# A change to a kernel

A Trainium2 kernel in Tile. Each change is traced through the code before it is run; then its result is given, and at the end why.

## The inputs

From the reference program:

~~~python
D_MODEL = 1024
BATCH = 1
SEQ = 1024
DEPTH = 2
CTX_LEN = 256
GRID_W = 64
N_MIXERS = 3
MIXER_POOL = 0
MIXER_ATTN = 1
MIXER_RET = 2
POOL_WINDOWS = (2, 4, 8, 16)
POOL_GROUP = D_MODEL // 4
ATTN_HEADS = 8
ATTN_KV_HEADS = 2
ATTN_HEAD_DIM = D_MODEL // ATTN_HEADS
ATTN_GROUP = ATTN_HEADS // ATTN_KV_HEADS
Q_BLOCK = 128
ROPE_THETA = 10000.0
RET_HEADS = 4
RET_DK = D_MODEL // RET_HEADS
RET_DV = 2 * D_MODEL // RET_HEADS
RET_CHUNK = 128
D_FF = 2816
CONV_WIDTH = 3
EPS = 1e-6
kernel_name = 'hybrid_pool_gqa_retention_convffn_dit'
_drawn_inputs = setup_inputs
def setup_inputs(seed: int = 0) -> dict:
    key = jax.random.key(seed)
    ks = jax.random.split(key, 22)
    n_pool, n_attn, n_ret = _layer_counts()
    d = D_MODEL
    def nrm(k, shape):
        return jax.random.normal(k, shape, jnp.float32)
    def w(k, shape, fan_in, gain=1.0):
        return nrm(k, shape) * (gain * fan_in ** -0.5)
    def ones_noise(k, shape):
        return 1.0 + 0.05 * nrm(k, shape)
    decay_base = jnp.asarray(np.log(2.0 ** (5 + np.arange(RET_HEADS)) - 1.0).astype(np.float32))
    return {
        'x': nrm(ks[0], (BATCH, SEQ, d)),
        'c': nrm(ks[1], (BATCH, d)),
        'ctx': nrm(ks[2], (BATCH, CTX_LEN, d)),
        'c_ctx': nrm(ks[3], (d,)),
        'ada_w': w(ks[4], (DEPTH, d, 6 * d), d, 0.5),
        'ada_b': 0.01 * nrm(ks[5], (DEPTH, 6 * d)),
        'norm_w': ones_noise(ks[6], (DEPTH, 2, d)),
        'pool_w': w(ks[7], (n_pool, 4, POOL_GROUP, POOL_GROUP), POOL_GROUP),
        'pool_b': 0.01 * nrm(ks[8], (n_pool, d)),
        'pool_scale': ones_noise(ks[9], (n_pool, d)),
        'attn_w_qkv': w(ks[10], (n_attn, d, (ATTN_HEADS + 2 * ATTN_KV_HEADS) * ATTN_HEAD_DIM), d),
        'attn_q_gain': ones_noise(ks[11], (n_attn, ATTN_HEAD_DIM)),
        'attn_k_gain': ones_noise(ks[12], (n_attn, ATTN_HEAD_DIM)),
        'attn_w_o': w(ks[13], (n_attn, ATTN_HEADS * ATTN_HEAD_DIM, d), ATTN_HEADS * ATTN_HEAD_DIM),
        'ret_w_in': w(ks[14], (n_ret, d, 2 * RET_HEADS * RET_DK + 2 * RET_HEADS * RET_DV), d),
        'ret_decay_logit': decay_base[None, None, :] + 0.1 * nrm(ks[15], (n_ret, 2, RET_HEADS)),
        'ret_gn_w': ones_noise(ks[16], (n_ret, RET_HEADS * RET_DV)),
        'ret_w_out': w(ks[17], (n_ret, RET_HEADS * RET_DV, d), RET_HEADS * RET_DV),
        'ffn_w_up': w(ks[18], (DEPTH, d, 2 * D_FF), d),
        'ffn_conv_w': w(ks[19], (DEPTH, CONV_WIDTH, 2 * D_FF), CONV_WIDTH),
        'ffn_conv_b': 0.01 * nrm(ks[20], (DEPTH, 2 * D_FF)),
        'ffn_w_down': w(ks[21], (DEPTH, D_FF, d), D_FF),
    }
def setup_inputs(seed=0):
    import zlib
    import numpy as np
    out = dict(_drawn_inputs(seed))
    spreads = {}
    factors = {'ctx': 8.0,
     'c_ctx': 3.441,
     'ada_b': 3.839,
     'pool_b': 8.0,
     'pool_scale': 3.914,
     'attn_q_gain': 8.0,
     'attn_k_gain': 8.0,
     'ffn_conv_b': 8.0}
    for name, (base, spread) in spreads.items():
        noise = np.random.default_rng([zlib.crc32(name.encode()), seed]).standard_normal(out[name].shape)
        drawn = base * np.exp(spread * noise) if base else spread * noise
        out[name] = __import__('jax').numpy.asarray(drawn.astype(out[name].dtype))
    for name, factor in factors.items():
        out[name] = (out[name] * factor).astype(out[name].dtype)
    return out
~~~

## The kernel

This version passes the check below. Parts that the changes do not touch are left out, as marked.

~~~python
from contextlib import ExitStack
import numpy as np
import concourse.bass as bass
import concourse.tile as tile
from concourse import mybir
from concourse.masks import make_identity
from concourse._compat import with_exitstack
F32 = mybir.dt.float32
F32R = mybir.dt.float32r
AF = mybir.ActivationFunctionType
ALU = mybir.AluOpType
AX = mybir.AxisListType
PSUM = bass.MemoryType.PSUM
DRAM = bass.MemoryType.DRAM
P = 128
D = 1024
KT = D // P
LAT = 1024
CTX = 256
TOK = LAT + CTX
NT = TOK // P
NLT = LAT // P
# ... lines 23 to 28 left out
GRID_W = 64
ROPE_THETA = 10000.0
WINDOWS = (2, 4, 8, 16)
SEGS = ((0, LAT), (LAT, CTX))
HEAP = 216
TM = 176
CH0 = ((0, 512), (512, 512), (1024, 256))
BAND = sum(P + w - 1 for w in WINDOWS)
# ... lines 37 to 41 left out
def _rope_table():
    pos = np.arange(LAT)
    axis = HD // 2
    inv = np.float32(ROPE_THETA) ** (-np.arange(0, axis, 2, dtype=np.float32) / np.float32(axis))
    row = (pos // GRID_W).astype(np.float32)[:, None] * inv
    col = (pos % GRID_W).astype(np.float32)[:, None] * inv
    t = np.concatenate([np.cos(row), np.cos(col), np.sin(row), np.sin(col)], axis=1)
    return np.ascontiguousarray(t.astype(np.float32))
def _band_table():
    t = np.zeros((P, BAND + EDGE), np.float32)
    p = np.arange(P)[:, None]
    o = BAND
    for g, w in enumerate(WINDOWS):
# ... lines 55 to 66 left out
def backbone(ctx: ExitStack, tc: tile.TileContext, io, out: bass.AP, dbg=None):
    nc = tc.nc
    x_in = io["x"].rearrange("b s d -> (b s) d")
    ctx_in = io["ctx"].rearrange("b s d -> (b s) d")
    ada_w = io["ada_w"]
    dram = ctx.enter_context(tc.tile_pool(name="dram", bufs=1, space=DRAM))
    x2_d = dram.tile([LAT, D], F32, name="x2_d")
    row_d = dram.tile([4, D], F32, name="row_d")
    nc.alloc_sbuf_tensor("arena", [P, HEAP * 256], F32)
    arena0 = nc.sbuf_base - HEAP * 1024
    cp = ctx.enter_context(tc.tile_pool(name="const", bufs=1))
    pp = ctx.enter_context(tc.tile_pool(name="psum", bufs=1, space=PSUM))
    ident = cp.tile([P, P], F32, name="ident")
    ones = cp.tile([P, 2, 32], F32, name="ones")
    c_t = cp.tile([P, KT, 32], F32, name="c_t")
    cols = cp.tile([P, 160], F32, name="cols")
    conv = [cp.tile([P, 4, 2 * NJ], F32, name=f"conv{l}") for l in range(2)]
    gain = cp.tile([P, 2, HD], F32, name="gain")
    mod = cp.tile([P, 2, 6, 2, KT], F32, name="mod")
    zs = cp.tile([P, KT, 2], F32, name="zs")
    mixa = cp.tile([P, 2, KT], F32, name="mixa")
    mixb = cp.tile([P, 2, KT], F32, name="mixb")
    st = cp.tile([P, 4, 16], F32, name="st")
    hs = cp.tile([P, 4, 4, 8], F32, name="hs")
    stt = cp.tile([P, 8, 4], F32, name="stt")
    placed = {}
    psum = pp.tile([P, 8 * 512], F32, name="psum")
    def at(kb, *shape, r=False):
        n, o = int(np.prod(shape)), int(round(kb * 1024))
        key = o, n, r
        if key not in placed:
            placed[key] = nc.alloc_sbuf_tensor_at(
                f"a{o}_{n}{'r' if r else ''}", [P, n], F32R if r else F32, offset=arena0 + o).ap()
        v = placed[key]
        if len(shape) == 2:
            v = v.rearrange("p (a b) -> p a b", b=shape[1])
        elif len(shape) == 3:
            v = v.rearrange("p (a b c) -> p a b c", b=shape[1], c=shape[2])
        return v
    class Ring:
        def __init__(self, items):
            self.items, self.n = list(items), 0
        def __call__(self):
            self.n += 1
            return self.items[(self.n - 1) % len(self.items)]
    def bank(b):
        return psum[:, b * 512 : (b + 1) * 512]
    tm_lat, tm_ctx = at(TM, NLT, D), at(TM + 4 * NLT, NT - NLT, D)
# ... lines 115 to 119 left out
    make_identity(nc, ident)
# ... lines 121 to 124 left out
    def split(hi, lo, src, lo_eng=None):
        nc.scalar.copy(hi, src)
        (lo_eng or nc.gpsimd).tensor_tensor(out=lo, in0=src, in1=hi.bitcast(F32), op=ALU.subtract)
    def mm3(ps, lh, ll, rh, rl, first, last):
        nc.tensor.matmul(ps, lh, rh, start=first, stop=False)
        nc.tensor.matmul(ps, lh, rl, start=False, stop=False)
        nc.tensor.matmul(ps, ll, rh, start=False, stop=last)
    def rstd_a(ss, n_mean, m, r):
        nc.vector.tensor_scalar(out=m, in0=ss, scalar1=1.0 / n_mean, scalar2=EPS, op0=ALU.mult, op1=ALU.add)
        nc.scalar.activation(r, m, AF.Sqrt)
    def rstd_b(m, r, t):
        nc.vector.reciprocal(r, r)
        nc.vector.scalar_tensor_tensor(out=t, in0=m, scalar=-0.5, in1=r, op0=ALU.mult, op1=ALU.mult)
        nc.vector.tensor_tensor(out=t, in0=t, in1=r, op=ALU.mult)
        nc.vector.scalar_tensor_tensor(out=r, in0=t, scalar=1.5, in1=r, op0=ALU.add, op1=ALU.mult)
    def rstd_from(ss, n_mean, m, r, t):
        rstd_a(ss, n_mean, m, r)
        rstd_b(m, r, t)
    ctx.enter_context(tc.manual_schedule())
    todo = []
    def on(t, *fns):
        for fn in fns:
# ... lines 147 to 170 stand in the diff
        nc.sync.dma_start(tm(i), src)
        if i == 2:
            nc.sync.dma_start(bands[0], io["band"][:, 0:BAND])
            nc.sync.dma_start(edges, io["band"][:, BAND : BAND + EDGE])
        if i == 4:
            nc.sync.dma_start(rcc[0:8], io["c"].rearrange("b (k p) -> (b k) p", p=P))
            nc.sync.dma_start(rcc[8:16], io["c_ctx"].rearrange("(k p) -> k p", p=P))
    def rows_load():
        nc.sync.dma_start(r0[0:48], ada_b_rows(io, 0))
        nc.sync.dma_start(r0[48:80], io["norm_w"].rearrange("l s (k p) -> (l s k) p", p=P))
        nc.sync.dma_start(r0[80:88], io["pool_b"].rearrange("l (k p) -> (l k) p", p=P))
        nc.sync.dma_start(r0[88:96], io["pool_scale"].rearrange("l (k p) -> (l k) p", p=P))
    def rows_load2():
        nc.sync.dma_start(r1[0:48], ada_b_rows(io, 1))
        for l in range(2):
            nc.sync.dma_start(rc[2 * l][0:88], io["ffn_conv_w"][l, 0:2].rearrange("t (k p) -> (t k) p", p=P))
            nc.sync.dma_start(rc[2 * l + 1][0:44], io["ffn_conv_w"][l, 2].rearrange("(k p) -> k p", p=P))
            nc.sync.dma_start(rc[2 * l + 1][44:88], io["ffn_conv_b"][l].rearrange("(k p) -> k p", p=P))
        nc.sync.dma_start(gain[:, 0], io["attn_q_gain"].partition_broadcast(P).rearrange("p a b -> p (a b)"))
        nc.sync.dma_start(gain[:, 1], io["attn_k_gain"].partition_broadcast(P).rearrange("p a b -> p (a b)"))
    loads, loaded, used = [], {}, set()
    units0 = (1, 2, 0, 4, 3, 5)
    tenant = {}
    def queue(key, kb, fn):
        loads.append((tenant.get(kb), fn))
        tenant[kb] = key
    def pump(key=None):
        used.add(key)
        while loads and loads[0][0] in used:
            loads.pop(0)[1]()
    def queue_ada(n, kb):
        def fn():
# ... lines 203 to 212 stand in the diff
            nc.sync.dma_start(pwr[:, g], io["pool_w"][0, g].rearrange("(k p) c -> p k c", p=P))
    adab = [cols[:, 16:64], cols[:, 112:160]]
    normw = cols[:, 64:96].rearrange("p (l s k) -> p l s k", l=2, s=2)
    poolb = cols[:, 96:104]
    poolscale = cols[:, 104:112]
    def rows_in(src, a, b):
        pt, n = one(), b - a
        nc.tensor.transpose(pt[:, 0:n], src[0:n], ident[0:n, 0:n])
        nc.vector.tensor_copy(cols[:, a:b], pt[:, 0:n])
    def silu_c():
        nc.scalar.activation(c_t[:, :, 0], cols[:, 0:8], AF.Silu)
        nc.scalar.activation(c_t[:, :, 1], cols[:, 8:16], AF.Silu)
    def rows_in2():
        pt = bank(6)
        nc.tensor.transpose(pt[:, 0:48], r1[0:48], ident[0:48, 0:48])
        nc.vector.tensor_copy(cols[:, 112:160], pt[:, 0:48])
        for l in range(2):
            pt = bank(6)
            nc.tensor.transpose(pt[:, 0:88], rc[2 * l][0:88], ident[0:88, 0:88])
            nc.tensor.transpose(pt[:, 88:176], rc[2 * l + 1][0:88], ident[0:88, 0:88])
            nc.vector.tensor_copy(conv[l], pt[:, 0:176].rearrange("p (t k) -> p t k", t=4))
    def to_row(src, n, r, ps, stg):
        nc.tensor.transpose(ps[0 : n * KT, 0:P], src, ident)
        nc.vector.tensor_copy(stg[0 : n * KT], ps[0 : n * KT, 0:P])
        nc.sync.dma_start(row_d[r : r + n].rearrange("s (k p) -> (s k) p", p=P), stg[0 : n * KT])
    def row_in(dst, r):
        nc.sync.dma_start(dst, row_d[r : r + 1].partition_broadcast(P).rearrange("p a b -> p (a b)"))
    def ada_mm(n):
        wt, k, ps = loaded.pop(n), n % KT, bank(7)[:, 0:256]
        for j in range(4):
            nc.tensor.matmul(
# ... lines 244 to 252 stand in the diff
        bias = adab[0][:, u * 8 : u * 8 + 8].rearrange("p (j b) -> p b j", b=2)
        for s in range(2):
            nc.vector.tensor_tensor(
                out=mod[:, 0, u, s].rearrange("p (j b) -> p b j", b=2), in0=ptv[:, :, :, s], in1=bias, op=ALU.add)
    def scale_cols(l, sub, streams):
        for s in range(streams):
            m = mod[:, l, 3 * sub + 1, s]
            nc.vector.scalar_tensor_tensor(
                out=m, in0=m, scalar=1.0, in1=normw[:, l, sub], op0=ALU.add, op1=ALU.mult)
    ss, mm_, rs, tt_ = (st[:, q, 0:NT] for q in range(4))
    def square(i, out_, on_act):
        if on_act:
            nc.scalar.activation(out_, tm(i), AF.Square, accum_out=ss[:, i : i + 1])
        else:
            nc.vector.scalar_tensor_tensor(
                out=out_, in0=tm(i), scalar=1.0, in1=tm(i), op0=ALU.mult, op1=ALU.mult, accum_out=ss[:, i : i + 1])
# ... lines 269 to 274 stand in the diff
            for g, w in enumerate(WINDOWS):
                n = w // 2 if v == 1 else w // 2 - 1
                q = BOFF[g] + (w // 2 - 1 if v == 1 else P)
                if n:
                    nc.gpsimd.tensor_copy(bands[v][:, q : q + n], edges[:, o : o + n])
                o += n
    def scale_band(i):
        v = 1 if i in (0, NLT) else 2 if i in (NLT - 1, NT - 1) else 0
        nc.vector.tensor_scalar(out=scaled[i], in0=bands[v], scalar1=rs[:, i : i + 1], scalar2=1.0,
                                op0=ALU.mult, op1=ALU.mult)
    def window(kt, o, n):
        g = kt // 2
        w = WINDOWS[g]
        so, sn = next((a, m) for a, m in SEGS if a <= o < a + m)
        tiles = list(range(o // P, (o + n) // P))
        tiles += [i for i in (tiles[0] - 1, tiles[-1] + 1) if so <= i * P < so + sn]
        parts = []
        for i in tiles:
            first = i * P - w // 2 + 1
            a, b = max(first, o), min(i * P + P + w // 2, o + n)
            if a < b:
                parts.append((i, a, b, BOFF[g] - first))
        ps = one()
        nc.tensor.matmul(ps[:, 0:n], zero[:, 0:P], zero[:, 0:n], start=True, stop=False)
        for q, (i, a, b, sh) in enumerate(parts):
            nc.tensor.matmul(ps[:, a - o : b - o], tm(i, kt * P, (kt + 1) * P), scaled[i][:, a + sh : b + sh],
                             start=False, stop=q == len(parts) - 1)
        hi, lo = (d[:, o : o + n] for d in dts[kt])
        split(hi, lo, ps[:, 0:n], nc.vector)
    def fold_scale(s, kt):
        g, b = divmod(kt, 2)
        hi, lo, a = pwl[s][0][:, g, b], pwl[s][1][:, g, b], mod[:, 0, 1, s, kt : kt + 1]
# ... lines 307 to 324 stand in the diff
        for g in range(4):
            for b in range(2):
                hi, lo = (d[:, i * P : (i + 1) * P] for d in dts[2 * g + b])
                mm3(ps[:, g * 256 : (g + 1) * 256], hi, lo, pwl[s][0][:, g, b], pwl[s][1][:, g, b], b == 0, b == 1)
        mixps[i] = ps
    mixps = {}
    def mix_out(i, eng):
# ... lines 332 to 338 stand in the diff
                k2 = slice(2 * g, 2 * g + 2)
# ... lines 340 to 345 stand in the diff
                for b in range(2):
                    nc.tensor.matmul(ps[:, 2 * k : 2 * k + 2], pwr[:, g, b, oc * P : (oc + 1) * P], zs[:, 2 * g + b],
                                     start=b == 0, stop=b == 1)
        psv = ps[:, 0 : 2 * KT].rearrange("p (k s) -> p k s", s=2)
# ... lines 350 to 356 stand in the diff
        square(i, xh2[i], True)
# ... lines 358 to 406 stand in the diff
            on(77, lambda i=i: norm2(i))
    on(75, lambda: rstd_of(0, 4))
    h2 = {0: (at(0, KT, 512, r=True), at(16, KT, 512, r=True)),
          512: (at(32, KT, 512, r=True), at(48, KT, 512, r=True)),
          LAT: (at(64, KT, CTX, r=True), at(72, KT, CTX, r=True))}
    hfr = Ring(at(152 + 2 * q, 512) for q in range(4))
    last = NJ - 1
    T3 = 0.648
    def ps_up(half, o, n):
        a = half * LAT + o if o < LAT else 2 * LAT + half * CTX + o - LAT
        return psum[:, a : a + n]
    class Ffn:
        def __init__(self, l, h, chunks, segs, raws, wups, wdns, ctx_fold, g_slots, cs, smalls):
            self.l, self.h, self.chunks, self.segs = l, h, chunks, segs
            self.T = sum(n for _, n in chunks)
            self.raws, self.wups, self.wdns, self.ctx_fold = raws, wups, wdns, ctx_fold
            self.g_slots, self.cs, self.small = g_slots, cs, smalls
            self.w_up = io["ffn_w_up"][l].rearrange("(k p) f -> p k f", p=P)
            self.raw, self.wd, self.g, self.c = {}, {}, {}, {}
            self.all_steps = [(half, o, n, k) for half in range(2) for o, n in chunks for k in range(KT)]
        def load(self, j, part, slot=None):
            wt = self.raws() if slot is None else slot
            if part < 2:
                c = part * DFF + j * P
# ... lines 431 to 433 left out
            self.raw[j, part] = wt
        def split_up(self, j, half):
            split(*self.wups[half], self.raw.pop((j, half)).rearrange("p (k f) -> p k f", k=KT))
        def fold(self, j):
            wt = self.raw[j, 2]
            if self.ctx_fold is not None:
                nc.gpsimd.tensor_tensor(out=self.ctx_fold, in0=wt, in1=self.g2[1], op=ALU.mult)
            nc.gpsimd.tensor_tensor(out=wt, in0=wt, in1=self.g2[0], op=ALU.mult)
        def split_down(self, j, slot=None):
            sl = slot or self.wdns()
            split(*sl[0], self.raw.pop((j, 2)))
# ... lines 445 to 451 left out
        def unit(self, j, i, half):
            gh, gl = self.g[j]
            wh, wl = self.wd[j][int(i >= NLT)]
            ps = self.small()
            c = half * 512
            mm3(ps, gh[:, i * P : (i + 1) * P], gl[:, i * P : (i + 1) * P], wh[:, c : c + 512], wl[:, c : c + 512],
                True, True)
            y = tm(i, c, c + 512)
            nc.vector.tensor_tensor(out=y, in0=y, in1=ps, op=ALU.add)
        def ident(self, j, half, a, b):
# ... lines 462 to 464 left out
        def taps(self, j, half, a, b):
# ... lines 466 to 468 left out
            def tap(t, lo, hi, d):
                nc.vector.scalar_tensor_tensor(
                    out=c[:, lo:hi], in0=ps_up(half, lo + d, hi - lo), scalar=cv[:, t, f : f + 1],
                    in1=c[:, lo:hi], op0=ALU.mult, op1=ALU.add)
# ... lines 473 to 475 left out
        def gate(self, j, a, b):
            c0, c1 = (c[:, a:b] for c in self.cs)
            nc.vector.tensor_tensor(out=c0, in0=c0, in1=c1, op=ALU.mult)
            gh, gl = self.g[j]
            split(gh[:, a:b], gl[:, a:b], c0, nc.vector)
        def conv_all(self, j, half):
            for so, sn in self.segs:
                self.ident(j, half, so, so + sn)
# ... lines 484 to 495 left out
        def block(self, j, steps, acts, units, lag):
            done = 0
            for si, s in enumerate(steps):
# ... lines 499 to 505 left out
        def steady(self, j, steps, units, lag, pops, side, single):
# ... lines 507 to 509 left out
            def add(si, fn):
                acts.setdefault(si, []).append(fn)
            add(0, lambda: self.load(j + 1, 0))
            if j:
                add(6, lambda: self.split_up(j, 1))
            add(mid, lambda: [self.load(j + 1, p) for p in (1, 2)])
            add(mid + 2, lambda: self.fold(j))
            if not single:
                add(mid + 5, lambda: self.split_down(j))
            used = 1 + max(si for si, st_ in enumerate(steps) if st_[0] == 0)
            add(max(mid + 8, used), lambda: self.split_up(j + 1, 0))
            def conv_a():
                ops = self.conv_all(j, 0)
                gap = max(1, (n - mid - 4) // (len(ops) + 1))
                for q, op in enumerate(ops):
                    add(mid + 1 + gap * (q + 1), op)
                add(mid + 2 + gap * len(ops), lambda: self.silu(0, self.T))
            if j:
                add(mid - 1, conv_a)
            for p in pops:
                add(p, lambda: side and side.pop(0)())
# ... lines 531 to 536 left out
    def hl(kb, *shape):
        n = int(np.prod(shape)) / 256
        return at(kb, *shape, r=True), at(kb + n, *shape, r=True)
    f0 = Ffn(0, h2, CH0, SEGS, raw, (hl(80, KT, P), hl(88, KT, P)), Ring([(hl(96, D), hl(104, D))]), at(156, D),
             Ring([hl(112, TOK)]), (at(122, TOK), at(127, TOK)), Ring(bank(b) for b in (5, 6, 7)))
    def play(pe, acts):
        acts = sorted(acts, key=lambda a: a[0])
# ... lines 544 to 561 left out
    def conv_acts(f, j, half, a, b, t):
        tp_ = f.taps(j, half, a, b)
        r = [(t, lambda: f.ident(j, half, a, b)), (t + 0.7, tp_[0]), (t + 1.3, tp_[1])]
        if half == 0:
            r.append((t + 2.0, lambda: f.silu(a, b)))
        return r
    co, ce = LAT, 511
    f0.g[0] = f0.g_slots()
    def queue_ffn(j, part, kb):
        queue((j, part, 0), kb, lambda: f0.load(j, part, at(kb, D)))
    for p in range(2):
        queue_ffn(0, p, raw_kb[p])
    for n in range(5 * KT, 6 * KT):
# ... lines 575 to 582 stand in the diff
    if dbg is not None:
        for i in range(NT):
            nc.sync.dma_start(dbg[0, i * P : (i + 1) * P], tm(i))
    turn_no = [0]
    def turn_h2(o, n, kt, banks):
        pt = banks()
        a = o // P
        for q in range(n // P):
            nc.tensor.transpose(pt[:, q * P : (q + 1) * P], xh2[a + q][:, kt * P : (kt + 1) * P], ident)
        s = 0 if o < LAT else 1
        sc, sh = mod[:, 0, 4, s, kt : kt + 1], mod[:, 0, 3, s, kt : kt + 1]
        hi, lo = (h[:, kt] for h in h2[o])
        f = hfr()[:, 0:n]
        nc.vector.tensor_scalar(out=f, in0=pt[:, 0:n], scalar1=sc, scalar2=sh, op0=ALU.mult, op1=ALU.add)
        nc.scalar.activation(hi, pt[:, 0:n], AF.Identity, scale=sc, bias=sh)
        eng = nc.gpsimd if turn_no[0] % 2 else nc.vector
        eng.tensor_tensor(out=lo, in0=f, in1=hi.bitcast(F32), op=ALU.subtract)
        turn_no[0] += 1
    def split_first(part):
        f0.split_up(0, part)
        pump((0, part, 0))
# ... lines 604 to 610 stand in the diff
    tp = Ring(bank(b) for b in (5, 6, 7))
    g2rows = [at(148 + 4 * s, D) for s in range(2)]
    f0.g2 = g2rows
    t3, t2 = Ring(bank(b) for b in (5, 6, 3)), Ring(bank(b) for b in (5, 6))
    turns = [(0.44, lambda kt=kt, o=o: turn_h2(o, 512, kt, t3)) for o in (0, 512) for kt in range(KT)]
    turns += [(0.22, lambda kt=kt: turn_h2(co, CTX, kt, t2)) for kt in range(KT)]
    ada5 = [(0.5, lambda k=k: ada_last(k)) for k in range(KT)]
    order = ups(f0, 0, 0) + ups(f0, 1, 0) + ups(f0, 0, 512) + ups(f0, 0, co) + ups(f0, 1, 512) + ups(f0, 1, co)
    pe = turns[:3]
    for n, item in enumerate(order):
        pe += [item] + turns[n + 3 : n + 4]
        if n % 2 and n >= 11:
            pe += ada5[(n - 11) // 2 : (n - 9) // 2]
    acts = [(0, lambda: split_first(0)), (0, lambda: split_first(1))]
    acts += [(0.1, lambda: rstd_of(4, NT))] + [(i - 2, lambda i=i: norm2(i)) for i in range(4, NT)]
    acts += conv_acts(f0, 0, 0, 0, ce, 12) + conv_acts(f0, 0, 1, 0, ce, 21)
    acts += conv_acts(f0, 0, 0, ce, LAT, 29) + conv_acts(f0, 0, 0, co, TOK, 33)
    acts += [(33, lambda: f0.split_up(1, 0)), (35, lambda: f0.fold(0)), (37, lambda: f0.split_down(0))]
    acts += conv_acts(f0, 0, 1, ce, LAT, 38) + conv_acts(f0, 0, 1, co, TOK, 41)
    acts += [(41.5, lambda: f0.gate(0, 0, LAT)), (43.5, lambda: f0.gate(0, LAT, TOK))]
    play(pe, acts)
    rows = {2: 2, 5: 3}
    accs = [at(132 + 4 * s, D) for s in range(2)]
    arow = [at(140 + 4 * q, D) for q in range(2)]
    ada_list = [(u, k) for u in range(6) for k in range(KT)]
    side = []
    def ada_load(n):
        if n < len(ada_list):
            u, k = ada_list[n]
            nc.sync.dma_start(arow[n % 2], ada_w[1, k * P : (k + 1) * P, u * D : (u + 1) * D])
    def ada_op(n):
# ... lines 642 to 644 left out
        for s in range(streams):
            acc = accs[s if streams == 2 else u % 2]
            def op(s=s, acc=acc):
                cc, wt = c_t[:, k, s : s + 1], arow[n % 2]
                if k == 0:
                    nc.vector.tensor_scalar(out=acc, in0=wt, scalar1=cc, scalar2=None, op0=ALU.mult)
                else:
                    nc.vector.scalar_tensor_tensor(out=acc, in0=wt, scalar=cc, in1=acc, op0=ALU.mult, op1=ALU.add)
                if s == streams - 1:
                    ada_load(n + 2)
            ops.append(op)
# ... lines 656 to 658 left out
    def ada_reduce(u, streams):
        av = [accs[s if streams == 2 else u % 2] for s in range(streams)]
        row = av[0][:, 0:256]
        bias = adab[1][:, u * 8 : u * 8 + 8].rearrange("p (j b) -> p b j", b=2)
        def add_up():
            ps = f0.small()[:, 0:256]
            for s, acc in enumerate(av):
                for j in range(4):
                    nc.tensor.matmul(
                        ps[32 * j : 32 * j + 32], ones[:, s], acc[:, j * 256 : (j + 1) * 256],
                        start=s == 0, stop=s == streams - 1, tile_position=(0, 32 * j))
            nc.vector.tensor_copy(row, ps)
        def turn():
            pt = f0.small()
            for b in range(2):
                nc.tensor.transpose(pt[:, b * P : (b + 1) * P], row[:, b * P : (b + 1) * P], ident)
            ptv = pt[:, 0:256].rearrange("p (b j r) -> p b j r", b=2, j=4)
            for s in range(streams):
                nc.vector.tensor_tensor(out=mod[:, 1, u, s].rearrange("p (j b) -> p b j", b=2), in0=ptv[:, :, :, s],
                                        in1=bias, op=ALU.add)
            if u in (1, 4):
                scale_cols(1, u // 3, streams)
        ops = [add_up, turn]
        if u in rows:
            ops.append(lambda: to_row(mod[:, 1, u, 0], 1, rows[u], f0.small(), av[0][:, 256 : 256 + P]))
# ... lines 684 to 688 left out
    for j in range(1, last):
        f0.steady(j, f0.all_steps, f0.units_of(j - 1), 15, (10, 13, 17, 20, 23, 46), side, True)
# ... lines 691 to 695 left out
    xh_, xf_ = at(104, D), at(108, D)
# ... lines 697 to 700 left out
    vlat, vc = at(TM + 32, NLT, KVH * HD), at(156, NT - NLT, KVH * HD)
    css = [at(158 + 0.5 * q, 2, 64) for q in range(2)]
    wraws = {}
    def wq_load(cg, q):
        wt = raw().rearrange("p (k f) -> p k f", k=2)
        nc.sync.dma_start(wt, w_qkv[:, 2 * q : 2 * q + 2, cg * 512 : (cg + 1) * 512])
        wraws[cg, q] = wt
    def wq_split(cg, q, eng=None):
        hi, lo = (w[:, 2 * q : 2 * q + 2] for w in wq[cg])
        split(hi, lo, wraws.pop((cg, q)), eng)
    def stream(i):
        return int(i >= NLT)
    def norm_a(i, xh):
        nc.scalar.activation(xh, tm(i), AF.Square, accum_out=st[:, 0, i : i + 1])
        rstd_a(st[:, 0, i : i + 1], D, st[:, 1, i : i + 1], st[:, 2, i : i + 1])
# ... lines 716 to 718 left out
    def turn_tile(i, l, sub, xh, f, hi, lo, banks, on_act=False):
        s = stream(i)
        for hf in range(2):
            pt = banks()
            for q in range(4):
                nc.tensor.transpose(pt[:, q * P : (q + 1) * P], xh[:, (4 * hf + q) * P : (4 * hf + q + 1) * P], ident)
            for q in range(4):
                kt = 4 * hf + q
                o, sc, sh = (f[:, kt * P : (kt + 1) * P], mod[:, l, 3 * sub + 1, s, kt : kt + 1],
                             mod[:, l, 3 * sub, s, kt : kt + 1])
                if on_act:
                    nc.scalar.activation(o, pt[:, q * P : (q + 1) * P], AF.Identity, scale=sc, bias=sh)
                else:
                    nc.vector.tensor_scalar(out=o, in0=pt[:, q * P : (q + 1) * P], scalar1=sc, scalar2=sh,
                                            op0=ALU.mult, op1=ALU.add)
# ... lines 734 to 746 left out
    mmb = Ring(bank(b) for b in (4, 0, 1, 2, 3))
    def project(i, cg, bank_=None):
# ... lines 749 to 751 left out
        ps = []
        def mm(k):
            if not k:
                ps.append(mmb() if bank_ is None else bank_)
            mm3(ps[0], hh[:, k], hlo[:, k], wh[:, k], wl[:, k], k == 0, k == KT - 1)
        def evac():
            if cg < 2:
                nc.scalar.copy(qk[:, 4 * cg : 4 * cg + 4].rearrange("p h d -> p (h d)"), ps[0])
            else:
                nc.scalar.copy(qk[:, HEADS:NH].rearrange("p h d -> p (h d)"), ps[0][:, 0:256])
                nc.scalar.copy(vlat[:, i] if i < NLT else vc[:, i - NLT], ps[0][:, 256:512])
        return [(T3, lambda k=k: mm(k)) for k in range(KT)] + [(0, evac)]
    def shape_qk(i, which, part):
# ... lines 765 to 770 left out
        if part == 0:
            nc.scalar.activation(tmp, qv, AF.Square)
            nc.vector.tensor_reduce(out=h_[:, 0], in_=tmp, axis=AX.X, op=ALU.add)
            rstd_a(h_[:, 0], HD, h_[:, 1], h_[:, 2])
            return
        if part == 1:
            rstd_b(h_[:, 1], h_[:, 2], h_[:, 3])
            nc.vector.tensor_tensor(out=qv, in0=qv, in1=h_[:, 2, :, None].broadcast_to([P, nh, HD]), op=ALU.mult)
        eng = nc.gpsimd if which == "q" else nc.vector
        if part == 1:
            eng.tensor_tensor(out=qv, in0=qv, in1=gain[:, int(which == "k"), None].broadcast_to([P, nh, HD]),
                              op=ALU.mult)
# ... lines 783 to 787 left out
        cosv, sinv = (css[i % 2][:, e, None].broadcast_to([P, nh, 64]).rearrange("p h (a d) -> p h a d", a=2)
                      for e in range(2))
        tv = tmp.rearrange("p h d -> p (h d)").rearrange("p (e h a d) -> p e h a d", e=2, a=2, d=32)
        nc.vector.tensor_tensor(out=tv[:, 1], in0=x2b, in1=sinv, op=ALU.mult)
        eng.tensor_tensor(out=tv[:, 0], in0=x1b, in1=sinv, op=ALU.mult)
        nc.vector.tensor_tensor(out=x2b, in0=x2b, in1=cosv, op=ALU.mult)
        nc.vector.tensor_tensor(out=x1b, in0=x1b, in1=cosv, op=ALU.mult)
        nc.vector.tensor_tensor(out=x1b, in0=x1b, in1=tv[:, 1], op=ALU.subtract)
        nc.vector.tensor_tensor(out=x2b, in0=x2b, in1=tv[:, 0], op=ALU.add)
    def turn_q(i, banks):
        for hf in range(2):
            pt = banks()
            for q in range(4):
                nc.tensor.transpose(pt[:, q * P : (q + 1) * P], qks[i % 2][:, 4 * hf + q], ident)
            nc.scalar.copy(tm(i, hf * 512, (hf + 1) * 512), pt)
    def turn_k(i):
        pt = tp()
        for q in range(KVH):
            nc.tensor.transpose(pt[:, q * P : (q + 1) * P], qks[i % 2][:, HEADS + q], ident)
        kv_ = pt[:, 0 : KVH * P].rearrange("p (h t) -> p h t", h=KVH)
        split(kth[:, :, i * P : (i + 1) * P], ktl[:, :, i * P : (i + 1) * P], kv_, nc.vector)
    nc.vector.tensor_scalar(out=gain[:, 0], in0=gain[:, 0], scalar1=HD ** -0.5, scalar2=None, op0=ALU.mult)
    u20 = f0.units_of(last - 1, (8, 9))
    u21 = f0.units_of(last, (8, 9))
    f0.g[last] = hl(64, TOK)
    def shape_acts(i, which, *times):
        n = 3 if i < NLT else 2
        return [(t, lambda p=p: shape_qk(i, which, p)) for p, t in enumerate(times[:n])]
    pe = (ups(f0, 0, co) + ups(f0, 0, 0) + ups(f0, 1, co)
          + zip_items(ups(f0, 1, 0), unit_items(f0, u20[0:4] + u21[0:4]))
          + zip_items(ups(f0, 0, 512), unit_items(f0, u20[4:12]))
          + zip_items(ups(f0, 1, 512), unit_items(f0, u20[12:20])))
    acts = (conv_acts(f0, last, 0, co, co + CTX, 3.5) + conv_acts(f0, last, 0, 0, ce, 8.2)
            + conv_acts(f0, last, 1, co, co + CTX, 10.4) + [(12.2, lambda: f0.gate(last, co, co + CTX))]
            + conv_acts(f0, last, 1, 0, ce, 20.9) + [(23.5, lambda: f0.gate(last, 0, ce))]
            + conv_acts(f0, last, 0, ce, LAT, 31.2))
    acts += [(0, lambda: f0.split_up(last, 1)), (0.5, lambda: f0.split_down(last - 1)),
             (1, lambda: f0.fold(last)), (8, lambda: f0.split_down(last, (hl(132, D), hl(140, D))))]
    acts += [(t, lambda q=q: wq_load(2, q)) for q, t in enumerate((0.6, 1.1, 3, 9))]
    acts += [(t, lambda q=q: wq_split(2, q)) for q, t in enumerate((20.9, 22, 24.5, 26.5))]
    acts += [(t, lambda q=q: wq_load(0, q)) for q, t in enumerate((27, 29, 31, 33))]
    acts += [(19.5, lambda: prep_a(8)), (22.6, lambda: prep_s(8)), (25, lambda: prep_b(8, True))]
    play(pe, acts)
    pe = (unit_items(f0, u21[4:10]) + [(0.9, lambda: prep_b(9, True))] + project(8, 2) + unit_items(f0, u21[10:16])
          + [(0.9, lambda: prep_b(0))] + unit_items(f0, u21[16:20]) + project(9, 2) + [(0.2, lambda: turn_k(8))])
    acts = conv_acts(f0, last, 1, ce, LAT, 0) + [(2.2, lambda: f0.gate(last, ce, LAT))]
# ... lines 834 to 841 left out
    for i in range(NLT):
        more = i + 1 < NLT
# ... lines 844 to 906 left out
    def turn_p(n):
        u, k = divmod(n, NT)
        pt = ptb()
# ... lines 910 to 932 left out
    acts = []
# ... lines 934 to 992 left out
    def out_half(i, half):
        oh, ol = osp[i % 2]
        ps = mmb()
# ... lines 996 to 1028 left out
    f1.raws = Ring(at(o, D) for o in (96, 100, 140, 144))
# ... lines 1030 to 1042 left out
    acts = (conv_acts(f1, last, 0, 0, ce, 5.3) + conv_acts(f1, last, 1, 0, ce, 13) + [(15.4, lambda: f1.gate(last, 0, ce))]
            + conv_acts(f1, last, 0, ce, LAT, 22.1))
    play(pe, acts)
    acts = conv_acts(f1, last, 1, ce, LAT, 0) + [(2.2, lambda: f1.gate(last, ce, LAT))]
# ... lines 1047 to 1074 left out
~~~

## The check

Each version is built for the chip and then run in the instruction-level simulator with its race detector on. The run must end, and the outputs must be finite and agree with the reference within bounds. A version can fail by a data race, a semaphore race, a deadlock, NaN or inf, wrong values, a read of memory that it has not written, or a refusal by the build. The simulator fills memory that was never written with NaN and refuses most reads of bytes that still belong to an earlier tile. Tile gives a tile its slot at its first write; tiles of one tag take their slots in the order in which the code first writes them, while other ready work may be reordered; a deadlock over slots is found when the kernel is built.

## Change 1, to the kernel above

~~~diff
--- before.py
+++ after.py
@@ -147,24 +147,20 @@
             todo.append((t, len(todo), fn))
     raw = Ring(at(160 + 4 * q, D) for q in range(4))
     dts = [(at(10 * k, TOK, r=True), at(10 * k + 5, TOK, r=True)) for k in range(KT)]
-    pwl = [(at(80 + 16 * s, 4, 2, 256, r=True), at(88 + 16 * s, 4, 2, 256, r=True)) for s in range(2)]
+    pwl = [(at(o, 4, 2, 256, r=True), at(o + 8, 4, 2, 256, r=True)) for o in (88, 120)]
     pwr = at(144, 4, 2, 256)
-    bw = 2.125
-    bands = [at(112 + bw * v, BAND) for v in range(3)]
-    scaled = [at(112 + bw * (3 + i), BAND) for i in range(NT)]
+    bands = [at(112 + 2.125 * v, BAND) for v in range(3)]
+    scaled = [at(112 + 2.125 * (3 + i), BAND) for i in range(NT)]
     edges = at(139.75, EDGE)
-    arow0 = Ring(at(140 + q, 256) for q in range(2))
-    stage, ones_t = at(142, P), at(142.5, P)
-    mixrow = [at(112 + 4 * s, D) for s in range(2)]
-    xh2 = [at(o, D) for o in (120, 124, 128, 132, 96, 100, 104, 108, 136, 116)]
-    ys = Ring(at(152 + 4 * q, D) for q in range(2))
-    r0, r1 = at(152, P), at(152.5, P)
-    rcc = at(155, P)
-    rc = [at(153 + 0.5 * q, P) for q in range(4)]
+    zero = at(152, 512, r=True)[0:1]
+    ones_t, stage, rcc, r0 = (at(156 + 0.5 * q, P) for q in range(4))
+    r1, rc = at(152, P), [at(152.5 + 0.5 * q, P) for q in range(4)]
+    arow0 = Ring(at(158 + q, 256) for q in range(2))
+    mixrow = [at(80 + 4 * s, D) for s in range(2)]
+    brow = [at(144 + 4 * s, D) for s in range(2)]
+    xh2 = [at(o, D) for o in (104, 108, 112, 116, 120, 124, 128, 132, 96, 100)]
+    ys = Ring(at(o, D) for o in (140, 136))
     one = Ring(bank(b) for b in range(7))
-    zero = at(156, 512, r=True)[0:1]
-    nc.gpsimd.memset(at(158, 512)[0:1], 0.0)
-    nc.scalar.copy(zero, at(158, 512)[0:1])
     nc.gpsimd.memset(ones_t, 1.0)
     for i in range(NT):
         src = x_in[i * P : (i + 1) * P] if i < NLT else ctx_in[(i - NLT) * P : (i - NLT + 1) * P]
@@ -203,10 +199,6 @@
             u, k = units0[n // KT], n % KT
             loaded[n] = at(kb, D)
             nc.sync.dma_start(loaded[n], ada_w[0, k * P : (k + 1) * P, u * D : (u + 1) * D])
-            if n == KT - 1:
-                pw_in()
-            if n == KT + 1:
-                rows_load2()
         queue(n, kb, fn)
     def pw_in():
         for g in range(4):
@@ -244,9 +236,13 @@
                 ps[32 * j : 32 * j + 32], c_t[:, k, :], wt[:, j * 256 : (j + 1) * 256],
                 start=k == 0, stop=k == KT - 1, tile_position=(0, 32 * j))
         pump(n)
-    def ada_out(u, pt):
+    def ada_row():
         row = arow0()
         nc.vector.tensor_copy(row, bank(7)[:, 0:256])
+        arows.append(row)
+    arows = []
+    def ada_turn(u, pt):
+        row = arows.pop()
         for b in range(2):
             nc.tensor.transpose(pt[:, b * P : (b + 1) * P], row[:, b * P : (b + 1) * P], ident)
         ptv = pt[:, 0:256].rearrange("p (b j r) -> p b j r", b=2, j=4)
@@ -269,6 +265,8 @@
     def rstd_of(a, b):
         rstd_from(ss[:, a:b], D, mm_[:, a:b], rs[:, a:b], tt_[:, a:b])
     def make_bands():
+        nc.gpsimd.memset(ys.items[0][0:1], 0.0)
+        nc.scalar.copy(zero, ys.items[0][0:1, 0:512])
         o = 0
         for v in (1, 2):
             nc.gpsimd.tensor_copy(bands[v], bands[0])
@@ -307,18 +305,22 @@
         nc.scalar.activation(hi, pwr[:, g, b], AF.Copy, scale=a)
         nc.vector.scalar_tensor_tensor(out=lo, in0=pwr[:, g, b], scalar=a, in1=hi.bitcast(F32),
                                        op0=ALU.mult, op1=ALU.subtract)
-    pairs = Ring(psum[:, q * D : (q + 1) * D] for q in range(3))
+    pairs = Ring(psum[:, q * D : (q + 1) * D] for q in range(2))
     def mix_cols():
         for s in range(2):
             nc.vector.tensor_tensor(out=mixa[:, s], in0=mod[:, 0, 2, s], in1=poolscale, op=ALU.mult)
-    def mix_row(s):
+    def mix_diag(s):
         y = ys()
         nc.vector.tensor_tensor(
             out=y.rearrange("p (k c) -> p k c", k=KT), in0=ident[:, None].broadcast_to([P, KT, P]),
             in1=mixa[:, s, :, None].broadcast_to([P, KT, P]), op=ALU.mult)
-        for c in (0, 512):
-            nc.tensor.matmul(bank(6), ones_t, y[:, c : c + 512], start=True, stop=True)
-            nc.scalar.copy(mixrow[s][:, c : c + 512], bank(6))
+        diags[s] = y
+    diags = {}
+    def mix_row(s):
+        y = diags[s]
+        for c, b in ((0, 4), (512, 5)):
+            nc.tensor.matmul(bank(b), ones_t, y[:, c : c + 512], start=True, stop=True)
+            nc.scalar.copy(mixrow[s][:, c : c + 512], bank(b))
     def mix(i):
         s = int(i >= NLT)
         ps = pairs()
@@ -332,7 +334,7 @@
         y = ys()
         nc.vector.tensor_tensor(out=y, in0=mixps.pop(i), in1=mixrow[int(i >= NLT)], op=ALU.mult)
         eng.tensor_tensor(out=tm(i), in0=tm(i), in1=y, op=ALU.add)
-    def shift_cols(ps):
+    def shift_a():
         for s in range(2):
             sh = mod[:, 0, 0, s]
             for g, w in enumerate(WINDOWS):
@@ -340,6 +342,7 @@
                 nc.vector.tensor_scalar(out=zs[:, k2, s], in0=sh[:, k2], scalar1=float(w), scalar2=1.0 / w,
                                         op0=ALU.mult, op1=ALU.mult)
             nc.vector.tensor_tensor(out=zs[:, :, s], in0=zs[:, :, s], in1=sh, op=ALU.subtract)
+    def shift_b(ps):
         for g in range(4):
             for oc in range(2):
                 k = 2 * g + oc
@@ -350,7 +353,6 @@
         for s in range(2):
             nc.vector.tensor_tensor(out=mixb[:, s], in0=psv[:, :, s], in1=poolb, op=ALU.add)
             nc.vector.tensor_tensor(out=mixb[:, s], in0=mixb[:, s], in1=mixa[:, s], op=ALU.mult)
-    brow = [at(144 + 4 * s, D) for s in range(2)]
     def add_bias(i, eng):
         eng.tensor_tensor(out=tm(i), in0=tm(i), in1=brow[int(i >= NLT)], op=ALU.add)
     def square2(i):
@@ -358,49 +360,58 @@
     def norm2(i):
         nc.vector.tensor_scalar(out=xh2[i], in0=tm(i), scalar1=rs[:, i : i + 1], scalar2=None, op0=ALU.mult)
     def arrive(n):
-        return 20.9 + 1.46 * n + 3 * (n >= KT)
-    raw_kb, early, late = (160, 164, 168, 172), (96, 100, 104, 108), (120, 124, 128, 132)
-    tenant.update({kb: "windows" for kb in late})
+        return 20.9 + 1.46 * n + 3 * (n > KT)
+    raw_kb = (160, 164, 168, 172)
+    tenant.update({kb: "windows" for kb in (112, 116)})
+    slots = 2 * (raw_kb + (80, 84, 104, 108)) + 2 * (raw_kb + (104, 108, 112, 116)) + 2 * raw_kb
     for n in range(5 * KT):
-        more = early if n < 2 * KT else late if n < 4 * KT else raw_kb
-        queue_ada(n, (raw_kb + more)[n % 8])
+        queue_ada(n, slots[n])
+        if n == 7:
+            queue("pw", None, pw_in)
     rows_load()
-    on(7, lambda: rows_in(rcc, 0, 16), silu_c)
-    on(26, lambda: rows_in(r0, 16, 112))
-    on(42, rows_in2)
-    on(8, make_bands)
+    on(8, lambda: rows_in(rcc, 0, 16), silu_c)
+    on(9, make_bands)
+    on(25, lambda: rows_in(r0, 16, 112))
     junk = Ring(at(64 + 4 * q, D) for q in range(4))
     for i in range(NT):
-        on(5 + 1.46 * i, lambda i=i: square(i, junk(), i % 3 < 2))
+        on(5 + 1.46 * i, lambda i=i: square(i, junk(), i % 2 == 0))
     on(12.8, lambda: rstd_of(0, 5))
     on(20.5, lambda: rstd_of(5, NT))
     for i in range(NT):
         on(15 if i < 5 else 22.5, lambda i=i: scale_band(i))
-    for c, (o, n) in enumerate(CH0):
-        for kt in range(KT):
-            on((15.8, 25, 38)[c] + kt * (1.15, 1.6, 0.7)[c], lambda kt=kt, o=o, n=n: window(kt, o, n))
-    on(44, lambda: pump("windows"))
+    for kt in range(KT):
+        on(15.8 + 1.4 * kt, lambda kt=kt: window(kt, 0, 512))
+        on(28 + 1.8 * kt, lambda kt=kt: window(kt, 512, 512))
+        on(42 + 0.8 * kt, lambda kt=kt: window(kt, LAT, CTX))
+    on(49, lambda: pump("windows"))
     for n in range(5 * KT):
         on(arrive(n), lambda n=n: ada_mm(n))
     for q, u in enumerate(units0[:5]):
-        on(arrive(KT * q + 7) + 0.1, lambda u=u, q=q: ada_out(u, bank(6) if q else one()))
-    on(arrive(7) + 0.2, lambda: scale_cols(0, 0, 2))
+        t = arrive(KT * q + 7) + 0.1
+        on(t, ada_row)
+        on(t + 1.3, lambda u=u, q=q: ada_turn(u, bank(6)))
+    on(arrive(7) + 1.5, lambda: scale_cols(0, 0, 2))
     for s in range(2):
         for kt in range(KT):
-            on((33.5, 48)[s] + 0.4 * kt, lambda s=s, kt=kt: fold_scale(s, kt))
-    t = arrive(15) + 0.2
-    on(t, mix_cols, lambda: mix_row(0))
-    on(54, lambda: mix_row(1))
-    t = arrive(23) + 0.2
-    on(t, lambda: shift_cols(bank(6)), lambda: to_row(mixb, 2, 0, bank(6), stage))
-    on(t + 0.1, lambda: [row_in(brow[s], s) for s in range(2)])
-    on(arrive(31) + 0.2, lambda: scale_cols(0, 1, 2))
+            on((33.5, 50)[s] + 0.4 * kt, lambda s=s, kt=kt: fold_scale(s, kt))
+    t = arrive(15) + 1.5
+    on(t, mix_cols, lambda: mix_diag(0))
+    on(t + 4, lambda: mix_diag(1))
+    on(t + 3, lambda: mix_row(0))
+    on(t + 7, lambda: mix_row(1))
+    t = arrive(23) + 1.5
+    on(t, shift_a)
+    on(t + 2, lambda: shift_b(bank(6)))
+    on(t + 6, lambda: to_row(mixb, 2, 0, bank(6), stage), lambda: [row_in(brow[s], s) for s in range(2)])
+    on(t + 8, rows_load2)
+    on(t + 16, rows_in2)
+    on(arrive(31) + 1.5, lambda: scale_cols(0, 1, 2))
     for n, i in enumerate((0, 1, 2, 3, 8, 9, 4, 5, 6, 7)):
-        t = 44 + 3.3 * n
+        t = 48 + 3.5 * n
         on(t, lambda i=i: mix(i))
-        t = max(t + 3, 50 + 2.4 * n)
+        t = max(t + 3, 53 + 2.4 * n)
         on(t, lambda i=i: mix_out(i, nc.gpsimd))
-        t = max(t + 3.5, 68 + 1.2 * n)
+        t = max(t + 3.5, 70 + 1.2 * n)
         on(t, lambda i=i: add_bias(i, nc.vector))
         on(t + 2, lambda i=i: square2(i))
         if i < 4:
@@ -575,8 +586,7 @@
         queue_ada(n, raw_kb[(n + 2) % 4])
     for n, (j, p) in enumerate(((0, 2), (1, 0), (1, 1), (1, 2))):
         queue_ffn(j, p, raw_kb[(n + 2) % 4])
-    raw = Ring(at(kb, D) for kb in (168, 172, 160, 164))
-    f0.raws = raw
+    raw.n += 2
     pump()
     for _, _, fn in sorted(todo, key=lambda e: e[:2]):
         fn()
@@ -604,7 +614,8 @@
     def ada_last(k):
         ada_mm(5 * KT + k)
         if k == KT - 1:
-            ada_out(5, bank(7)[:, 256:512])
+            ada_row()
+            ada_turn(5, bank(7)[:, 256:512])
             to_row(mod[:, 0, 5], 2, 0, bank(7), stage)
             for s in range(2):
                 row_in(g2rows[s], s)
~~~

### Trace

1. The diff, hunk by hunk.
- Layout (KiB): `pwl[0]` moves to 88-104 and `pwl[1]` to 120-136. `zero`, `r1` and `rc` share 152-154.5. `ones_t`, `stage`, `rcc` and `r0` take 156-158, and `arow0` takes 158-160.
- `mixrow` moves to 80-88, `brow` stays at 144-152, `xh2` becomes 104..132 plus 96 and 100, and `ys` becomes 140, 136.
- `queue_ada` no longer calls `pw_in` and `rows_load2`.
- `ada_out` becomes `ada_row` plus `ada_turn`, joined by the list `arows`.
- `make_bands` now fills `zero` through `ys.items[0]`.
- `pairs` shrinks to 2 (banks 0-3), and `mix_row` splits into `mix_diag` and `mix_row` on banks 4 and 5.
- `shift_cols` splits into `shift_a` and `shift_b`.
- The timetable and load slots change, `raw` is advanced by 2, and `ada_last` calls the two halves.

2. `zero`. Is it written before a read? `make_bands` runs at t=9: a memset of 140[0:1], then `nc.scalar.copy(zero, ys.items[0][0:1, 0:512])`. The first `window` is at 15.8. The next writer of these bytes is `rows_load2`. It runs at arrive(23)+1.5+8, with arrive(23) = 20.9+33.58+3 = 57.48, so at 66.98. The last window is at 42+5.6 = 47.6, so `zero` is alive for all its reads.

3. Load slots. `slots` has 16+16+8 = 40 entries.
- Trips n=0..7 go out at the first `pump()` with `pw_in` behind them; `tenant.get(None)` is None, which is in `used`.
- n=12 and 13 (80, 84) wait for keys 4 and 5. n=20 and 21 (104, 108) wait for 14 and 15. n=22 and 23 (112, 116) wait for "windows", pumped at 49.
- `ada_mm(22)` is at 56.02, so the FIFO is open in time.
- n=36..39 wait on 32..35, each four trips earlier. `loaded.pop(n)` always finds its entry.
- Overwriting 112-120 after 49 hits bands and `scaled[0]`, whose last read was 47.6.

4. `arows`. Does bank 7 get restarted before its copy? `ada_row` for q=0 is at 31.12+0.1 = 31.22, and `ada_mm(8)` is at 32.58. For q=1, 45.9 stands against 47.26. Each pop comes 1.3 after its append, before the next append. `scale_cols` at 32.62 follows the turn at 32.52, and `mix_cols` at 47.3 follows 47.2. `shift_a` at 58.98 follows 58.88.

5. `ys` and `diags`. `mix_diag(0)` takes 140 at 47.3 and `mix_diag(1)` takes 136 at 51.3. That overlays `scaled[8]` and `scaled[9]`, which are dead since 47.6. `mix_row(0)` reads at 50.3, and the first `mix_out` at 53 takes 140. `mix_row(1)` reads 136 at 54.3, and the second `mix_out` takes 136 at 55.4. The order holds with 1.1 to spare.

6. `pairs` with two entries. `mix` n is at 48+3.5n and `mix_out` n at max(51+3.5n, 53+2.4n). Reuse by n+2 is at 55+3.5n: 55 against 53 for n=0, 58.5 against 55.4 for n=1, and a margin of 4 later. Banks 0-3 have no `one()` user left after 47.6 in the printed schedule. Banks 4 and 5 serve `mix_row` alone there.

7. `brow` over `pwr`. The last `pwr` readers are `fold_scale` (52.8) and `shift_b` (60.98). The `row_in` calls come at 64.98 and `add_bias` first at 70. `mixrow` at 80-88 is written from 50.3, after `ada_mm(13)` at 42.88.

8. `pwl` lifetimes against `xh2`. `pwl[0]` is hi 88-96 and lo 96-104, each 4·2·256·4 = 8 KiB. `fold_scale` fills it at 33.5-36.3. Its readers are `mix(i)` for i<8, through `pwl[s][1][:, g, b]`. The order is (0,1,2,3,8,9,4,5,6,7), so i=4,5,6,7 are n=6..9, at 69, 72.5, 76 and 79.5.

9. Does anything write 96-104 before 79.5? `xh2[8]` = 96-100 and `xh2[9]` = 100-104, and `square2(i)` does `square(i, xh2[i], True)`.
- For i=8, n=4: mix 62, `mix_out` max(65, 62.6) = 65, `add_bias` max(68.5, 74.8) = 74.8, `square2` 76.8.
- For i=9, n=5: mix 65.5, `mix_out` 68.5, `add_bias` max(72, 76) = 76, `square2` 78.

Both are emitted before `mix(7)` at 79.5, while `mix(6)` at 76 just precedes them. The emission is `sorted(todo, key=lambda e: e[:2])`, so this order is fixed. `mix(7)` has s=0 and reads all of `pwl[0][1]` after it holds squares of token tiles 8 and 9. No line refills it.

10. Effect. In `mm3` the term `lh @ rl` should add a tiny correction. Now it adds the window output times squared activations, summed over 256 rows. Tokens 896-1023 get errors far above the intended values. All the bytes are finite and written, so nothing turns NaN. Ordering the accesses by dependency only enforces the wrong order, so no race is needed.

11. The rest of `xh2`. `xh2[0..3]` (104-120) are written from 72, after `ada_mm(31)` at 69.16. `xh2[4..7]` (120-136) come after `mix(9)` at 65.5, the last reader of `pwl[1]`. Those close.

12. `stage` (156.5) and `arow0` (158) overlap `hfr` 156-160 during the feed-forward phase. `ada_last(7)` follows order item 25, while the turns end at item 20, and each `hfr` buffer is consumed inside its own `turn_h2`. `raw.n += 2` makes the next item 168, then 172, 160, 164, the sequence of the removed ring.

13. Weighing. The only fault found is certain on every schedule: the low half of `pwl[0]` is overwritten by `square2(8)` and `square2(9)` before `mix(7)` reads it. The run should end with finite but wrong latent tokens, which also spread through attention.

Verdict before the run: it gives wrong values (chance of passing: 4 in 100).

### Result

The version read memory that it had not written, or went out of bounds.

~~~text
RuntimeError: Attempt to read data for sbuf tensor a98304_2048r_113 (id: 44) accessed memory that's potentially conflicting with
  - a98304_1024_155 (line 98, id: 86)
~~~

## Trying a fix

Step 9 found it: `a98304_2048r` is the low half of `pwl[0]` at 96 KiB, and `a98304_1024` is `xh2[8]`. The slots need reordering by time. Separately, `rstd_of(0, 4)` at 75 now precedes `square2(3)` at 75.6, so it moves too.

~~~diff
--- before.py
+++ after.py
@@ -159,5 +159,5 @@
     mixrow = [at(80 + 4 * s, D) for s in range(2)]
     brow = [at(144 + 4 * s, D) for s in range(2)]
-    xh2 = [at(o, D) for o in (104, 108, 112, 116, 120, 124, 128, 132, 96, 100)]
+    xh2 = [at(o, D) for o in (120, 124, 128, 132, 104, 108, 96, 100, 112, 116)]
     ys = Ring(at(o, D) for o in (140, 136))
     one = Ring(bank(b) for b in range(7))
@@ -417,5 +417,5 @@
         if i < 4:
             on(77, lambda i=i: norm2(i))
-    on(75, lambda: rstd_of(0, 4))
+    on(76, lambda: rstd_of(0, 4))
     h2 = {0: (at(0, KT, 512, r=True), at(16, KT, 512, r=True)),
           512: (at(32, KT, 512, r=True), at(48, KT, 512, r=True)),
~~~

`xh2[6]` and `xh2[7]` take 96 and 100 at 84.5 and 88, after `mix(7)` at 79.5. Tiles 0 to 3 take 120-136 after `mix(9)`; the others use loads' slots, free after 69.16. Tiles 0 to 3 are also turned before the convolution reaches 122, which the failing order likely violated. `rstd_of` at 76 sits between 75.6 and 77. The remaining risk is a left-out line that uses 112-116 early. Chance of passing: 85 in 100.

The patched version passed the check.

The pass confirms that the patched version ends with values in bounds; it was not run on a chip. The patch cures the refused overlay by slot order and gives up no part of the change. Moving `rstd_of(0, 4)` to 76 rests on the printed times: no run tested it alone. The forecast's early convolution reach into 122 guesses at left-out lines of `play` and `ups`. No further place to mend shows in the printed lines.

## Why change 1 failed

The deciding rule, shown by the message, is that the simulator refuses most reads under one tensor's name once another tensor has taken the bytes, a plain matmul operand's among them; it fires before any output is compared. Before the change, 96-112 held `pwl[1]`, whose last reader `mix(9)` came before the squares of tiles 4 to 7 placed there.

The second fault follows another rule: a read gets the last write emitted before it. Timed ahead of `square2(3)`, `rstd_of(0, 4)` takes tile 3's old sum, whatever the semaphores.

A chip would be harmed, by the code: the emitted order puts activation squares where `mix(7)` needs weight corrections. That was not run.

The trace in hindsight. Steps 8 and 9 reached the real pair, with the right times. Step 10 went wrong in naming the outcome: "All the bytes are finite and written, so nothing turns NaN". It assumed that a read of bytes which another tensor had taken would simply go through, and that the run would end in wrong numbers. The message shows that the simulator refuses such a read. The printed `at` points the same way: it allocates a separate named tensor per offset, size and type, so the two are different owners of the same bytes. Step 13 carried the same error into "finite but wrong".

Step 3 gives 47.6 as the last read of `bands` and `scaled[0]`, which is too late: `scale_band` last reads `bands` at 22.5, and the last window that uses `scaled[0]` is `window(7, 0, 512)` at 25.6. Its conclusion holds all the same.

The trace missed a second fault, so step 13's single fault is not the whole list. For i=3 (n=3) `add_bias` is at 73.6 and `square2` at 75.6, but `rstd_of(0, 4)` stays at 75. It therefore reads the `ss` column of tile 3 as `square` left it before the mix, and `norm2(3)` at 77 scales by that stale value. The patched version moves `rstd_of(0, 4)` to 76. This fault would give wrong values and is not what the message reports.

Step 11 says "Those close" after looking at first writes alone. It did not follow `xh2[4]` at 120-124 into the feed-forward phase, where `conv_acts` at 12 writes 122-124 while turns of columns 512-1023 are likely still to come. That rests on left-out lines, and the patched version has only tiles 0 to 3 in 120-136.

To carry over. When buffers at fixed offsets are re-laid and work is reordered by times, compare each overlay's first write with the last read of the old tensor, and each moved producer with its unmoved consumers. If a read comes later under the old name, with no write under that name in between, forecast this simulator's refusal, which most such reads meet, as a plain matmul's operand does here, rather than wrong values.
